# Two-layer hybrid block: attention, gated linear attention, convolution module and feed-forward

A Trainium2 kernel in raw Bass, and a series of changes to it. Each change is traced through the code, then its result is given.

SP streams weight units through two `w_raw` slots; ACT and DVE split each into high and low parts, and PE forms each unit's product from three high/low terms in PSUM slots 0 and 1. ACT and DVE evacuate the slots, Pool sums squares and moves caches and biases, and the other PSUM banks hold means, transposes and attention work. In the projection phase, PE's `qk_mean` writes a mean square into `sum_ps(s)`, ACT's `evac_rest` takes its root into the single buffer `sumsq`, and DVE's `evac_rest` takes the reciprocal and scales one tile of `proj`. Five queues run independently, with most weight loops written as `Fori`. All order between engines comes from counting semaphores such as `gemm_done`, `slot_free`, `qk_ms`, `qk_std` and `qk_norm`.

## The inputs

The reference program's inputs, by name, type and shape:

~~~text
x_prompt: float32 [1, 512, 1024]
x_sample: float32 [1, 32, 1024]
cache_a_k: float32 [1, 1, 256, 8, 64]
cache_a_v: float32 [1, 1, 256, 8, 64]
state_b: float32 [1, 1, 4, 64, 128]
cache_c: float32 [1, 1, 30, 1024]
norm_mix_g: float32 [2, 1024]
norm_ffn_g: float32 [2, 1024]
w_in_ab: float32 [1, 1024, 3088]
a_q_norm_g: float32 [1, 64]
a_k_norm_g: float32 [1, 64]
a_rel_bias: float32 [1, 8, 192]
b_gate_w_up: float32 [1, 16, 256]
b_gate_b: float32 [1, 256]
b_out_norm_g: float32 [1, 128]
w_out_ab: float32 [1, 1024, 1024]
c_w_pw1: float32 [1, 1024, 2048]
c_b_pw1: float32 [1, 2048]
c_w_dw: float32 [1, 31, 1024]
c_b_dw: float32 [1, 1024]
c_ln_g: float32 [1, 1024]
c_ln_b: float32 [1, 1024]
c_w_pw2: float32 [1, 1024, 1024]
c_b_pw2: float32 [1, 1024]
w_ffn_up: float32 [2, 1024, 4096]
w_ffn_down: float32 [2, 4096, 1024]
~~~

## The kernel

This version passes the check below. Parts that the changes do not touch are left out, as marked.

~~~python
from contextlib import ExitStack
import concourse.bass as bass
from concourse import mybir
F32 = mybir.dt.float32
F32R = mybir.dt.float32r
ACT = mybir.ActivationFunctionType
ALU = mybir.AluOpType
AX = mybir.AxisListType
P = 128
D = 1024
KT = D // P
SEQ, DEC = 512, 32
TOK = SEQ + DEC
HALF = TOK // 2
TT = SEQ // P
NF = 4 * D // D
CHUNK = 64
HA, DA = 8, 64
HB, DKB, DVB = 4, 64, 128
PAST = 256
NREL = 192
RANK = 16
CONV = 31
PAD = CONV - 1
CW = SEQ + PAD + DEC
FW = PAD + CW
EPS = 1e-6
NEG = -1e30
# ... lines 29 to 32 left out
U_END = U_FFN1 + 8 * NF
FFN_ORDER = [("up", 0)] + [s for c in range(1, NF) for s in (("up", c), ("down", c - 1))] + [("down", NF - 1)]
X_MIX0, X_CAT, X_FFN0, X_MIX1, X_PW2, X_FFN1 = (8 * n for n in range(6))
V_MIX, V_FFN, V_B1, V_BDW, V_LNG, V_LNB, V_B2, V_GB, V_ON, V_QG, V_KG = 0, 16, 32, 48, 56, 64, 72, 80, 82, 83, 84
V_N = 85
T_Q, T_K, T_V, T_QB, T_KB, T_VB, T_GB = 0, 4, 8, 12, 14, 16, 20
N_PROJ = 24
def tile0(u):
    return 8 + 2 * u + (2 if u >= U_PW2 else 0)
def levels():
    return [64 >> n for n in range(7)]
def hybrid_kernel(nc, x_prompt, x_sample, cache_a_k, cache_a_v, state_b, cache_c, norm_mix_g, norm_ffn_g,
# ... lines 45 to 49 left out
    def sb(stack, name, shape, dt=F32):
        return stack.enter_context(nc.sbuf_tensor(name, shape, dt))
    def sem(name):
        return ctx.enter_context(nc.semaphore(name))
# ... lines 54 to 67 left out
    w_dw = sb(ctx, "w_dw", [P, KT, CONV])
    cc_T = sb(ctx, "cc_T", [P, KT, PAD])
    gate_w = sb(ctx, "gate_w", [RANK, HB * DKB])
    state = sb(ctx, "state", [P, 2, DVB])
    state_s = sb(ctx, "state_s", [P, 2, DVB])
    sq = sb(ctx, "sq", [P, 2, CW])
    sumsq = sb(ctx, "sumsq", [P, TOK])
    rstd = sb(ctx, "rstd", [P, CW])
    xn = sb(ctx, "xn", [P, 3, TOK])
    small = sb(ctx, "small", [P, 16])
# ... lines 78 to 84 left out
    with ExitStack() as over:
        x_rows = sb(over, "x_rows", [P, TT + 1, D])
        dw_rows = sb(over, "dw_rows", [CONV, D])
        cc_rows = sb(over, "cc_rows", [PAD, D])
    with ExitStack() as over:
        v_rows = sb(over, "v_rows", [P, TT + 1, HA * DA])
# ... lines 91 to 100 left out
    with ExitStack() as over:
# ... lines 102 to 122 left out
        with ExitStack() as mix:
            glu = sb(mix, "glu", [P, KT, FW])
            cv = sb(mix, "cv", [P, KT, CW])
            sig = sb(mix, "sig", [P, 2, TOK])
            ccn = sb(mix, "ccn", [PAD, 2, D])
        y_rows = sb(over, "y_rows", [P, 2, TT + 1, P])
        y_fin = sb(over, "y_fin", [P, 2, TOK])
    bt = proj[:, T_V:T_V + 2, :]
    eb = proj[:, T_V + 2:T_V + 4, :]
    ps = ctx.enter_context(nc.psum_tensor("ps", [P, 8, 512], F32))
    rel_dram = nc.dram_tensor("rel_scratch", (HA, P, 640), F32, kind="Internal").ap()
    def slot(m):
        return ps[:, 2 * m:2 * m + 2, 0:HALF]
    def flat(m):
        return ps[:, 2 * m:2 * m + 2, :].rearrange("p a b -> p (a b)")
    def halves(ap):
        return ap.rearrange("p (a t) -> p a t", a=2)
    def sum_ps(n, w=HALF):
        return ps[:, 4 + 2 * n:6 + 2 * n, 0:w]
    def frames(c):
        return slice(c * P, c * P + (P if c < TT else DEC))
    def width(c):
        return P if c < TT else DEC
    x_landed = [sem(f"x_landed{c}") for c in range(TT + 1)]
    rows_landed = sem("rows_landed")
# ... lines 148 to 159 left out
    wlr_hi, wlr_lo = sem("wlr_hi"), sem("wlr_lo")
    qk_sq_a, qk_sq_v, qk_ms, qk_std, qk_norm = (sem(n) for n in ("qk_sq_a", "qk_sq_v", "qk_ms", "qk_std", "qk_norm"))
    rel_built, rel_stored, bias_landed, bias_ready = (sem(n) for n in (
        "rel_built", "rel_stored", "bias_landed", "bias_ready"))
# ... lines 164 to 175 left out
    ob_sq, ob_ms, ob_std, ob_cat = (sem(n) for n in ("ob_sq", "ob_ms", "ob_std", "ob_cat"))
    glu_edges, conv_step, conv_ready, cvmean, cv_centred, cv_sq, cv_var, cv_std, cv_norm, cv_silu = (
        sem(n) for n in ("glu_edges", "conv_step", "conv_ready", "cvmean", "cv_centred", "cv_sq",
                         "cv_var", "cv_std", "cv_norm", "cv_silu"))
    y_ready, y_T, y_stage = sem("y_ready"), sem("y_T"), sem("y_stage")
# ... lines 181 to 183 left out
    def sum_flat(n):
        return ps[:, 4 + 2 * n:6 + 2 * n, :].rearrange("p a b -> p (a b)")
    def keys(n):
        return (n % 5 + 1) * P if n % 5 < TT else PAST + DEC
    def kd_bank(n):
        return 6 - 2 * n
    def rows_group(g):
        if g < 15:
            c, kind = g // 3, g % 3
            M = width(c)
            return (k_rows, v_rows, vb_rows)[kind][0:M, c, :], ps[0:M, g % 4, :]
        q = g - 15
        return ck_T[:, 2 * q:2 * q + 2, :].rearrange("p a t -> p (a t)"), ps[:, g % 4, :]
    def ob_root(act, h):
        act.wait_ge(ob_ms, h + 1)
        if h >= 1:
            act.wait_ge(ob_cat, h)
        act.activation(halves(sumsq[:]), sum_ps(h % 2), ACT.Sqrt, bias=eps[:, 0:1]).then_inc(ob_std, 1)
    block = ctx.enter_context(nc.Block())
    def w_view(w):
        return w.rearrange("(k p) n -> p k n", p=P)
    @block.sync
    def _(sp):
        xp = x_prompt[0].rearrange("(c p) d -> c p d", p=P)
        for c in range(TT):
            sp.dma_start(x_rows[:, c, :], xp[c]).then_inc(x_landed[c], 16)
        sp.dma_start(x_rows[0:DEC, TT, :], x_sample[0]).then_inc(x_landed[TT], 16)
        def stream(u0, units, source, first=False):
            if first:
                for s in range(2):
                    sp.dma_start(w_raw[:, s], source(s)).then_inc(w_landed[s], 16)
            with sp.Fori(1 if first else 0, units // 2) as i:
                for s in range(2):
                    sp.wait_ge(w_lo, i * 2 + (u0 + s - 1))
                    sp.dma_start(w_raw[:, s], source(i * 2 + s)).then_inc(w_landed[s], 16)
        def columns(w, at=0):
            v = w_view(w)
            return lambda n: v[:, :, bass.ds(n * 256 + at, 256)]
        def ffn(layer, u0):
            for n, (way, c) in enumerate(FFN_ORDER):
                src = (columns(w_ffn_up[layer], c * D) if way == "up"
                       else columns(w_ffn_down[layer][c * D:(c + 1) * D, :]))
                stream(u0 + 4 * n, 4, src)
        stream(U_IN, 12, columns(w_in_ab[0]), first=True)
        stream(U_OUT, 4, columns(w_out_ab[0]))
        ffn(0, U_FFN0)
# ... lines 230 to 233 left out
        for k in range(KT):
            sp.wait_ge(y_stage, 2 * (k + 1))
            sp.dma_start(yp[:, :, k * P:(k + 1) * P], y_rows[:, k % 2, 0:TT, :]).then_inc(y_stored[k % 2], 16)
            sp.dma_start(y_sample[0][:, k * P:(k + 1) * P], y_rows[0:DEC, k % 2, TT, :])\
                .then_inc(y_stored[k % 2], 16)
        for n in range(2):
            sp.wait_ge(y_stored[n], 32 * (KT // 2))
    @block.gpsimd
    def _(pool):
        steps = [0]
        def own(ins):
            ins.then_inc(p_step, 1)
            steps[0] += 1
            pool.wait_ge(p_step, steps[0])
# ... lines 248 to 264 left out
            own(pool.memset(second, DKB ** -0.5))
            own(pool.affine_select(out=second, in_=second, compare_op=ALU.is_ge, fill=0.0, base=0,
                                   pattern=[[-2 * s, na], [0, s]], channel_multiplier=1))
            own(pool.affine_select(out=second, in_=second, compare_op=ALU.is_ge, fill=0.0, base=s - 1,
                                   pattern=[[2 * s, na], [0, s]], channel_multiplier=-1))
        pool.affine_select(out=masks[:, 7, :], in_=masks[:, 7, :], compare_op=ALU.not_equal, fill=DKB ** -0.5,
                           base=0, pattern=[[-1, P]], channel_multiplier=1).then_inc(consts, 1)
        pool.wait_ge(rel_built, 3)
        pool.dma_start(rel_dram, rel_u[:].to_broadcast((HA, P, 640))).then_inc(rel_stored, 16)
        pool.wait_ge(rel_stored, 16)
        def sum_squares(n, k, parity, first):
            pool.wait_ge(sq_ready, k + (8 * n + 1))
            if first:
                pool.tensor_copy(sumsq[:], sq[:, parity, 0:TOK]).then_inc(sumsq_step, 1)
            else:
                pool.wait_ge(sumsq_step, k + 8 * n)
                pool.tensor_tensor(sumsq[:], sumsq[:], sq[:, parity, 0:TOK], ALU.add).then_inc(sumsq_step, 1)
        def sum_all(n):
            sum_squares(n, 0, 0, True)
            for k in range(1, 4):
                sum_squares(n, k, k % 2, False)
            with pool.Fori(1, KT // 4) as i:
                for q in range(4):
                    sum_squares(n, i * 4 + q, q % 2, False)
        for k in range(KT):
            sum_squares(0, k, k % 2, k == 0)
        pool.wait_ge(qk_norm, 10)
        pool.wait_ge(lr_done, 1)
        pool.dma_start(ck_rows[:], cache_a_k[0, 0].rearrange("(a p) h d -> p a (h d)", p=P)).then_inc(late_landed, 16)
        pool.dma_start(cv_rows[:], cache_a_v[0, 0].rearrange("(a p) h d -> p a (h d)", p=P)).then_inc(late_landed, 16)
        def load_bias(h):
            src = bass.AP(tensor=rel_dram.tensor, offset=h * P * 640 + P - 1, ap=[[640 - 1, P], [1, 512]])
            pool.dma_start(bias[:, h % 2, :], src).then_inc(bias_landed, 16)
            pool.wait_ge(bias_landed, 16 * (h + 1))
            pool.memset(bias[0:CHUNK, h % 2, 512 - CHUNK:512], NEG).then_inc(bias_ready, 1)
        load_bias(0)
        load_bias(1)
        pool.wait_ge(rows_out[0], 8)
        pool.wait_ge(rows_out[1], 7)
        for rows, prompt, sample in ((k_rows, ak_prompt, ak_sample), (v_rows, av_prompt, av_sample)):
            pool.dma_start(prompt[0, 0].rearrange("(c p) h d -> p c (h d)", p=P), rows[:, 0:TT, :])\
                .then_inc(stored, 16)
            pool.dma_start(sample[0, 0].rearrange("t h d -> t (h d)"), rows[0:DEC, TT, :]).then_inc(stored, 16)
        for h in range(2, HA):
            pool.wait_ge(score_read, 5 * (h - 1))
            load_bias(h)
        pool.wait_ge(state_ready, 20)
        pool.dma_start(sb_prompt[0, 0].rearrange("(a b) k v -> (b k) a v", b=2), state[:]).then_inc(stored, 16)
        pool.dma_start(sb_sample[0, 0].rearrange("(a b) k v -> (b k) a v", b=2), state_s[:]).then_inc(stored, 16)
        sum_all(1)
        sum_all(2)
        pool.wait_ge(gemm_done, tile0(U_PW1))
        pool.memset(glu[:, :, 0:PAD], 0.0).then_inc(glu_edges, 1)
        pool.tensor_copy(glu[:, :, PAD + SEQ:PAD + SEQ + PAD], cc_T[:]).then_inc(glu_edges, 1)
        pool.wait_ge(slot_free[0], tile0(U_PW2) // 2)
        pool.wait_ge(slot_free[1], tile0(U_PW2) // 2)
        pool.dma_start(cc_prompt[0, 0], ccn[:, 0, :]).then_inc(stored, 16)
        pool.dma_start(cc_sample[0, 0], ccn[:, 1, :]).then_inc(stored, 16)
        sum_all(3)
        pool.wait_ge(stored, 16 * 8)
    @block.scalar
    def _(act):
        steps = [0]
        def own(ins):
            ins.then_inc(a_step, 1)
            steps[0] += 1
            act.wait_ge(a_step, steps[0])
        rows = lambda v: v.rearrange("a (r p) -> (a r) p", p=P)
        for at, n, src in ((V_MIX, 16, rows(norm_mix_g)), (V_FFN, 16, rows(norm_ffn_g)), (V_B1, 16, rows(c_b_pw1)),
                           (V_BDW, 8, rows(c_b_dw)), (V_LNG, 8, rows(c_ln_g)), (V_LNB, 8, rows(c_ln_b)),
                           (V_B2, 8, rows(c_b_pw2)), (V_GB, 2, rows(b_gate_b)), (V_ON, 1, b_out_norm_g)):
            act.dma_start(vec_rows[at:at + n, :], src).then_inc(rows_landed, 16)
        for at, src in ((V_QG, a_q_norm_g), (V_KG, a_k_norm_g)):
            for b in range(2):
                act.dma_start(vec_rows[at:at + 1, b * DA:(b + 1) * DA], src).then_inc(rows_landed, 16)
        act.dma_start(wlr[:], w_view(w_in_ab[0])[:, :, N_PROJ * P:N_PROJ * P + RANK]).then_inc(rows_landed, 16)
        act.dma_start(dw_rows[:], c_w_dw[0]).then_inc(rows_landed, 16)
        act.dma_start(cc_rows[:], cache_c[0, 0]).then_inc(rows_landed, 16)
        act.dma_start(gate_w[:], b_gate_w_up[0]).then_inc(rows_landed, 16)
        act.dma_start(rel[:], a_rel_bias[0]).then_inc(rows_landed, 16)
        act.dma_start(state_s[:], state_b[0, 0].rearrange("(a b) k v -> (b k) a v", b=2)).then_inc(rows_landed, 16)
        def split_hi(u, i, d):
            s = d % 2
            act.wait_ge(w_landed[s], i * 16 + 16 * (u // 2 + d // 2 + 1))
            if not (u == 0 and isinstance(i, int) and i == 0 and d < 2):
                act.wait_ge(gemm_done, i * 2 * 2 + (tile0(u + d - 2) + 2))
            act.activation(w_h[:, s], w_raw[:, s], ACT.Copy).then_inc(w_hi, 1)
        def phase(u0, units, evacuate, last=False):
            with act.Fori(0, units // 2) as i:
                for s in range(2):
                    split_hi(u0, i, s + 1)
                    evacuate(i, s)
        def square(n, k, parity, ready, at):
            act.wait_ge(ready, at)
            if not (n == 0 and isinstance(k, int) and k < 2):
                act.wait_ge(sumsq_step, k + (8 * n - 1))
            act.activation(sq[:, parity, 0:TOK], resid_tile(k), ACT.Square).then_inc(sq_ready, 1)
        def resid_tile(k):
            return resid[:, k, :] if isinstance(k, int) else \
                resid[:, bass.ds(k, 1), :].rearrange("p o t -> p (o t)")
        act.wait_ge(rows_landed, 16 * 19)
        act.wait_ge(consts, 1)
        act.activation(wlr_h[:, :, 0:RANK], wlr[:], ACT.Copy).then_inc(wlr_hi, 1)
        for k in range(KT):
            square(0, k, k % 2, slot_free[k % 2], k // 2 + 1)
        split_hi(0, 0, 0)
        def norm(n, x0):
            act.wait_ge(ms_ready, n + 1)
            act.activation(halves(sumsq[:]), sum_ps(0), ACT.Sqrt, bias=eps[:, 0:1]).then_inc(std_ready, 1)
            for k in range(KT):
                act.wait_ge(xn_ready, 8 * n + k + 1)
                act.activation(x_h[:, k, :], xn[:, k % 3, :], ACT.Copy).then_inc(xh_ready, 1)
        norm(0, X_MIX0)
        def proj_tile(t):
            return proj[:, bass.ds(t, 1), :].rearrange("p o (a t) -> p (o a) t", a=2)
        def evac_qk(i, s):
            act.wait_ge(gemm_done, i * 4 + (tile0(s) + 1))
            act.activation(proj_tile(i * 4 + 2 * s), slot(0), ACT.Copy)
            act.activation(qk_sq[:, bass.ds(i * 4 + 2 * s, 1), :].rearrange("p o (a t) -> p (o a) t", a=2),
                           slot(0), ACT.Square).then_inc(slot_free[0], 1)
        def evac_rest(i, s):
            act.wait_ge(gemm_done, i * 4 + (tile0(4 + s) + 1))
            act.activation(proj_tile(i * 4 + (8 + 2 * s)), slot(0), ACT.Copy).then_inc(slot_free[0], 1)
            act.wait_ge(qk_ms, i * 2 + (s + 1))
            act.wait_ge(qk_norm, i * 2 + (s + 2))
            act.activation(halves(sumsq[:]), sum_ps(s), ACT.Sqrt, bias=eps[:, 0:1]).then_inc(qk_std, 1)
        phase(0, 4, evac_qk)
        phase(4, 8, evac_rest)
        act.wait_ge(lr_done, 1)
        act.activation(halves(lr[:]), ps[0:RANK, 4:6, 0:HALF], ACT.Copy).then_inc(lr_ready, 1)
        act.wait_ge(slot_free[1], tile0(U_OUT) // 2)
        act.activation(proj[:, T_GB:T_GB + 4, :], proj[:, T_GB:T_GB + 4, :], ACT.Silu).then_inc(silu_done, 1)
        for g in range(0, 17, 2):
            act.wait_ge(rows_T, g + 1)
            dst, src = rows_group(g)
            act.activation(dst, src, ACT.Copy).then_inc(rows_out[0], 1)
        for n in range(2):
            act.wait_ge(gate_done, n + 1)
            if n:
                act.wait_ge(gate_ln, 2)
            own(act.activation(halves(gl_a[:]), sum_ps(n), ACT.Abs, bias=vecs[:, V_GB + n:V_GB + n + 1]))
            act.activation(gl_a[:], gl_a[:], ACT.Exp, scale=-1.0).then_inc(gate_abs, 1)
            act.wait_ge(gate_abs, n + 1)
            act.activation(gl_a[:], gl_a[:], ACT.Ln, bias=1.0).then_inc(gate_ln, 1)
            act.wait_ge(gate_ln, 2 * n + 2)
        for n in range(2):
            act.wait_ge(bt_ready, 5 * (n + 1))
            act.activation(eb[:, n, :], bt[:, n, :], ACT.Exp, scale=1.0 / 16).then_inc(eb_ready, 1)
        def exp_scores(n):
            M, nk = width(n % 5), keys(n)
            act.wait_ge(nmax_ready, n + 1)
            act.activation(prob[0:M, n % 3, 0:nk], prob[0:M, n % 3, 0:nk], ACT.Exp, bias=small[0:M, 4 + n % 3:5 + n % 3],
                           accum_out=small[0:M, 8 + n % 3:9 + n % 3]).then_inc(exp_done, 1)
# ... lines 418 to 428 left out
        def copy_o(n):
            h, c = n // 5, n % 5
            b = h % 2 * DA
            act.wait_ge(o_done, n + 1)
            act.activation(proj[b:b + DA, T_Q + h // 2, frames(c)], ps[b:b + DA, 4 + n % 2, 0:width(c)],
                           ACT.Copy).then_inc(o_copied, 1)
# ... lines 435 to 444 left out
        for n in range(2):
            act.wait_ge(kd_T, n + 1)
            src = kd_bank(n)
            act.activation(kd_rows[:, 0:TT, n * P:(n + 1) * P], ps[:, src, :].rearrange("p (c f) -> p c f", f=P),
                           ACT.Copy)
            act.activation(kd_rows[0:DEC, TT, n * P:(n + 1) * P], ps[0:DEC, src + 1, 0:P], ACT.Copy)\
                .then_inc(kd_rows_ready, 1)
        for n in range(2):
            act.wait_ge(lev_diff, n + 1)
            act.activation(lev[:, 0:2, 0:SEQ], lev[:, 0:2, 0:SEQ], ACT.Exp, scale=1.0 / 16)
            act.activation(lev[:, 2:7, :], lev[:, 2:7, :], ACT.Exp, scale=1.0 / 16).then_inc(lev_exp, 1)
            for m in (range(9) if n == 0 else range(9, 20)):
# ... lines 457 to 480 left out
        def squares_of(n, u0):
            def evacuate(i, s):
                for m in range(2):
                    square(n, i * 4 + (2 * s + m), m, slot_free[m], i * 2 + (tile0(u0 + s) // 2 + 1))
            return evacuate
        phase(U_OUT, 4, squares_of(1, U_OUT))
        norm(1, X_FFN0)
        def hidden(layer, c, u0):
            base = 4 * 8 * layer + 8 * c
            def evacuate(i, s):
                for m in range(2):
                    act.wait_ge(gemm_done, i * 4 + (tile0(u0 + s) + m + 1))
                    act.activation(halves(relu[:, m, :]), slot(m), ACT.Relu).then_inc(slot_free[m], 1)
                    act.wait_ge(relu2_done, i * 4 + (base + 2 * s + m + 1))
                    act.activation(hid_h[c % 2][:, bass.ds(i * 4 + (2 * s + m), 1), :].rearrange("p o t -> p (o t)"),
                                   relu2[:, m, :], ACT.Copy).then_inc(hidh_done, 1)
            return evacuate
        def ffn(layer, u0, last):
            for n, (way, c) in enumerate(FFN_ORDER):
                u = u0 + 4 * n
                if way == "up":
                    phase(u, 4, hidden(layer, c, u))
                elif c < NF - 1:
                    phase(u, 4, lambda i, s: None)
                else:
                    last(u)
        ffn(0, U_FFN0, lambda u: phase(u, 4, squares_of(2, u)))
        norm(2, X_MIX1)
        def gate(i, s):
            act.wait_ge(gemm_done, i * 4 + (tile0(U_PW1 + s) + 1))
            act.activation(halves(sig[:, s, :]), slot(0), ACT.Sigmoid,
                           bias=vecs[:, bass.ds(i * 2 + (V_B1 + 8 + s), 1)]).then_inc(slot_free[0], 1)
        phase(U_PW1, 8, gate)
        act.wait_ge(gemm_done, tile0(U_PW2) - 1)
        act.activation(ccn[:, 0, :], flat(0)[0:PAD, :], ACT.Copy).then_inc(slot_free[0], 1)
        for k in range(KT):
            act.wait_ge(cv_centred, k + 1)
            if k >= 2:
                act.wait_ge(cv_var, k - 1)
            act.activation(sq[:, k % 2, :], cv[:, k, :], ACT.Square).then_inc(cv_sq, 1)
        act.wait_ge(cv_var, KT)
        act.activation(rstd[:].rearrange("p (a t) -> p a t", a=2), sum_ps(1, CW // 2), ACT.Sqrt,
                       bias=eps[:, 0:1]).then_inc(cv_std, 1)
        for k in range(KT):
            act.wait_ge(cv_norm, k + 1)
            if k >= 3:
                act.wait_ge(xl_ready, X_PW2 + k - 2)
            for to, of in ((slice(0, SEQ), slice(0, SEQ)), (slice(SEQ, TOK), slice(SEQ + PAD, CW))):
                ins = act.activation(xn[:, k % 3, to], cv[:, k, of], ACT.Silu, scale=vecs[:, V_LNG + k:V_LNG + k + 1],
                                     bias=vecs[:, V_LNB + k:V_LNB + k + 1])
            ins.then_inc(cv_silu, 1)
            act.wait_ge(cv_silu, k + 1)
            act.activation(x_h[:, k, :], xn[:, k % 3, :], ACT.Copy).then_inc(xh_ready, 1)
        phase(U_PW2, 4, squares_of(3, U_PW2))
        norm(3, X_FFN1)
        act.wait_ge(stored, 16 * 8)
        def y_out(u):
            for i in range(2):
                for s in range(2):
                    if u + 2 * i + s + 1 < U_END:
                        split_hi(u, i, s + 1)
                    for m in range(2):
                        k = 4 * i + 2 * s + m
                        act.wait_ge(y_T, k + 1)
                        if k >= 2:
                            act.wait_ge(y_stored[k % 2], 32 * (k // 2))
                        b = sum_flat(k % 2)
                        act.activation(y_rows[:, k % 2, 0:TT, :], b[:, 0:SEQ].rearrange("p (c f) -> p c f", f=P),
                                       ACT.Copy).then_inc(y_stage, 1)
                        act.activation(y_rows[0:DEC, k % 2, TT, :], b[0:DEC, 512:512 + P], ACT.Copy)\
                            .then_inc(y_stage, 1)
        ffn(1, U_FFN1, y_out)
    @block.tensor
    def _(pe):
# ... lines 555 to 560 left out
        for k in range(KT):
            ins = pe.transpose(ps[:, 6, k * PAD:(k + 1) * PAD], cc_rows[:, k * P:(k + 1) * P], ident[0:PAD, 0:PAD])
        ins.then_inc(vec_T, 1)
        for k in range(KT):
            if k >= 2:
                pe.wait_ge(slot_free[k % 2], k // 2)
            for c in range(TT + 1):
                if k == 0:
                    pe.wait_ge(x_landed[c], 16)
                M = width(c)
                ins = pe.transpose(flat(k % 2)[:, c * P:c * P + M], x_rows[0:M, c, k * P:(k + 1) * P],
                                   ident[0:M, 0:M])
            ins.then_inc(gemm_done, 1)
        def mean_of(dst, src, w, n=HALF, start=True, stop=True):
            for a in range(2):
                ins = pe.matmul(dst[:, a, :], w[:], src[:, a * n:(a + 1) * n], start=start, stop=stop)
            return ins
        def norm(n):
            pe.wait_ge(sumsq_step, 8 * (n + 1))
            mean_of(sum_ps(0), sumsq, mean_d).then_inc(ms_ready, 1)
        def tile(s, m, xh, xl, ready=None):
            for k in range(KT):
                if ready:
                    ready(k)
                w = slice(m * P, (m + 1) * P)
                for q, (a, b) in enumerate(((w_h, xh), (w_h, xl), (w_l, xh))):
                    for t in range(2):
                        ins = pe.matmul(ps[:, 2 * m + t, 0:HALF], a[:, s, k, w], b[:, k, t * HALF:(t + 1) * HALF],
                                        start=(k == 0 and q == 0), stop=(k == KT - 1 and q == 2))
            ins.then_inc(gemm_done, 1)
        def unit(u0, i, s, xh, xl, ready=None):
            pe.wait_ge(w_lo, i * 2 + (u0 + s + 1))
            for m in range(2):
                pe.wait_ge(slot_free[m], i * 2 + tile0(u0 + s) // 2)
                tile(s, m, xh, xl, ready if s == 0 and m == 0 else None)
        def project(u0, units, xh, xl, x0=None, before=lambda i, s: None, after=lambda i, s: None):
            ready = None if x0 is None else (lambda k: pe.wait_ge(xl_ready, x0 + k + 1))
            with pe.Fori(0, units // 2) as i:
                for s in range(2):
                    before(i, s)
                    unit(u0, i, s, xh, xl, ready)
                    after(i, s)
        norm(0)
        project(0, 4, x_h, x_l, X_MIX0)
        def qk_mean(i, s):
            if s == 0:
                pe.wait_ge(slot_free[0], tile0(4) // 2)
            else:
                pe.wait_ge(qk_sq_v, 4)
            pe.wait_ge(qk_norm, i * 2 + (s + 1))
            src = qk_sq[:, bass.ds(i * 2 + s, 1), :].rearrange("p o t -> p (o t)")
            mean_of(sum_ps(s), src, mean_ha).then_inc(qk_ms, 1)
        project(4, 8, x_h, x_l, before=qk_mean)
        pe.wait_ge(wlr_lo, 1)
        pe.wait_ge(qk_std, 8)
        for k in range(KT):
            for q, (a, b) in enumerate(((wlr_h, x_h), (wlr_h, x_l), (wlr_l, x_h))):
                for t in range(2):
                    ins = pe.matmul(ps[:, 4 + t, 0:HALF], a[:, k, :], b[:, k, t * HALF:(t + 1) * HALF],
                                    start=(k == 0 and q == 0), stop=(k == KT - 1 and q == 2))
        ins.then_inc(lr_done, 1)
        pe.wait_ge(slot_free[0], tile0(U_OUT) // 2)
        pe.wait_ge(slot_free[1], tile0(U_OUT) // 2)
        pe.wait_ge(qk_norm, 10)
        for g in range(17):
            if g >= 4:
                pe.wait_ge(rows_out[g % 2], (g - 4) // 2 + 1)
            if g == 15:
                pe.wait_ge(late_landed, 32)
            for n in range(4):
                if g < 15:
                    c = g // 3
                    src = proj[:, (T_K, T_V, T_VB)[g % 3] + n, frames(c)]
                    ins = pe.transpose(ps[0:width(c), g % 4, n * P:(n + 1) * P], src, ident[:])
                else:
                    f = 2 * (g - 15) + n // 2
                    ins = pe.transpose(ps[:, g % 4, n * P:(n + 1) * P], ck_rows[:, n % 2, f * P:(f + 1) * P], ident[:])
            ins.then_inc(rows_T, 1)
        pe.wait_ge(lr_ready, 1)
        for n in range(2):
            mean_of(sum_ps(n), lr, gate_w[:, n * P:(n + 1) * P]).then_inc(gate_done, 1)
        def scores(n):
            h, c = n // 5, n % 5
            b, M = h % 2 * DA, width(c)
            if n >= 2:
                pe.wait_ge(score_read, n - 1)
            q = proj[b:b + DA, T_Q + h // 2, frames(c)]
            k = proj[b:b + DA, T_K + h // 2, :]
            if c < TT:
                ins = pe.matmul(ps[0:M, n % 2, 0:keys(n)], q, k[:, 0:keys(n)], start=True, stop=True)
            else:
                pe.matmul(ps[0:M, n % 2, 0:PAST], q, ck_T[b:b + DA, h // 2, :], start=True, stop=True)
                ins = pe.matmul(ps[0:M, n % 2, PAST:PAST + DEC], q, k[:, SEQ:TOK], start=True, stop=True)
            ins.then_inc(score_done, 1)
        def key_tiles(n):
            return [(j, min(P, keys(n) - j * P)) for j in range((keys(n) + P - 1) // P)]
        def turn(n):
            M = width(n % 5)
            pe.wait_ge(prob_ready, n + 1)
            if n >= 2:
                pe.wait_ge(probT_ready, n - 1)
            for j, w in key_tiles(n):
                ins = pe.transpose(ps[0:w, 2 + n % 2, j * M:(j + 1) * M], prob[0:M, n % 3, j * P:j * P + w],
                                   ident[0:M, 0:M])
            ins.then_inc(probT_done, 1)
# ... lines 666 to 690 left out
        for n in range(2):
            pe.wait_ge(kd_ready, n + 1)
            for c in range(TT + 1):
                M = width(c)
# ... lines 695 to 697 left out
        def head_of(m):
            return 2 * (m // 10) + m % 2, m % 10 // 2, m % 2 * DKB
        def pairs(m):
            h, c, b = head_of(m)
            M = width(c)
# ... lines 703 to 706 left out
            for n in range(0 if c < TT else 2, 8):
                l = lev[b:b + DKB, n, frames(c)] if n < 7 else proj[b:b + DKB, T_KB + h // 2, frames(c)]
                r = l if n < 7 else proj[b:b + DKB, T_QB + h // 2, frames(c)]
                at = 2 * (m % 2) + n // 4
                ins = pe.matmul(ps[0:M, at, n % 4 * P:n % 4 * P + M], l, r, start=True, stop=True)
            ins.then_inc(pairs_done, 1)
        def outputs(m):
            h, c, b = head_of(m)
            M = width(c)
            if m >= 2:
                pe.wait_ge(state_ready, m - 1)
            pe.matmul(ps[b:b + DKB, 6 + m % 2, 0:DVB], kd_rows[0:M, c, h * DKB:(h + 1) * DKB],
                      vb_rows[0:M, c, h * DVB:(h + 1) * DVB], start=True, stop=True).then_inc(kv_done, 1)
            pe.wait_ge(pair_ready, m + 1)
            if m >= 2:
                pe.wait_ge(ob_ready, m - 1)
            o = ps[:, 4 + m % 2, 0:M]
            ins = pe.matmul(o, vb_rows[0:M, c, h * DVB:(h + 1) * DVB], pair[0:M, m % 2, 0:M], start=True, stop=(c == 0))
            if c:
                st = state if c < TT else state_s
                ins = pe.matmul(o, st[b:b + DKB, h // 2, :], qe[b:b + DKB, h // 2, frames(c)], start=False, stop=True)
            ins.then_inc(ob_done, 1)
        pe.wait_ge(kd_rows_ready, 2)
# ... lines 730 to 760 left out
        for n in range(2):
            at = SEQ if n == 0 else SEQ + PAD + DEC
            for k in range(KT):
                ins = pe.transpose(flat(n)[0:PAD, k * P:(k + 1) * P], glu[:, k, at:at + PAD], ident[:])
            ins.then_inc(gemm_done, 1)
        for k in range(KT):
            pe.wait_ge(conv_ready, k + 1)
            ins = mean_of(sum_ps(0, CW // 2), cv[:, k, :], mean_d, CW // 2, k == 0, k == KT - 1)
        ins.then_inc(cvmean, 1)
        for k in range(KT):
            pe.wait_ge(cv_sq, k + 1)
            mean_of(sum_ps(1, CW // 2), sq[:, k % 2, :], mean_d, CW // 2, k == 0, k == KT - 1).then_inc(cv_var, 1)
        project(U_PW2, 4, x_h, x_l, X_PW2)
        norm(3)
        def last_down(u, h, l):
            def rows_of(k):
                pe.wait_ge(y_ready, k + 1)
                if k >= 2:
                    pe.wait_ge(y_stage, 2 * (k - 1))
                for c in range(TT + 1):
                    ins = pe.transpose(sum_flat(k % 2)[0:width(c), c * P:(c + 1) * P], y_fin[:, k % 2, frames(c)],
                                       ident[:])
                ins.then_inc(y_T, 1)
            for i in range(2):
                for s in range(2):
                    pe.wait_ge(w_lo, u + 2 * i + s + 1)
                    for m in range(2):
                        k = 4 * i + 2 * s + m
                        pe.wait_ge(slot_free[m], tile0(u + 2 * i + s) // 2)
                        tile(s, m, h, l)
                        if k >= 1:
                            rows_of(k - 1)
            rows_of(KT - 1)
        ffn(1, U_FFN1, X_FFN1, last_down)
    @block.vector
    def _(dve):
        steps = [0]
        def own(ins):
            ins.then_inc(v_step, 1)
            steps[0] += 1
            dve.wait_ge(v_step, steps[0])
        dve.engine_nop().then_inc(hidl_done, 2)
        dve.engine_nop().then_inc(qk_norm, 2)
        dve.wait_ge(rows_landed, 16 * 19)
        near = 384 + NREL - 1
        dve.tensor_copy(rel_u[:, 0, 0:383], rel[:, NREL - 1:NREL].to_broadcast((HA, 383))).then_inc(rel_built, 1)
        dve.tensor_copy(rel_u[:, 0, 383:near], rel[:, ::-1]).then_inc(rel_built, 1)
        dve.tensor_copy(rel_u[:, 0, near:640], rel[:, 0:1].to_broadcast((HA, 640 - near))).then_inc(rel_built, 1)
        dve.wait_ge(vec_T, 1)
        own(dve.tensor_copy(vecs[:], ps[:, 4, 0:V_N]))
        for k in range(4):
            dve.tensor_scalar(g_qk[:, k:k + 1], vecs[:, V_QG:V_QG + 1], DA ** -0.5, None, ALU.mult)
            dve.tensor_copy(g_qk[:, 4 + k:5 + k], vecs[:, V_KG:V_KG + 1])
        dve.wait_ge(vec_T, 2)
        dve.tensor_copy(w_dw[:].rearrange("p k c -> p (k c)"), ps[:, 5, 0:KT * CONV])
        dve.wait_ge(vec_T, 3)
        dve.tensor_copy(cc_T[:].rearrange("p k c -> p (k c)"), ps[:, 6, 0:KT * PAD]).then_inc(vec_ready, 1)
        dve.wait_ge(wlr_hi, 1)
        dve.tensor_tensor(wlr_l[:, :, 0:RANK], wlr[:], wlr_h[:, :, 0:RANK].bitcast(F32), ALU.subtract)\
            .then_inc(wlr_lo, 1)
        for k in range(KT):
            dve.wait_ge(gemm_done, k + 1)
            dve.tensor_copy(resid[:, k, :], flat(k % 2)[:, 0:TOK]).then_inc(slot_free[k % 2], 1)
        def split_lo(u, i, d):
            s = d % 2
            dve.wait_ge(w_hi, i * 2 + (u + d + 1))
            dve.tensor_tensor(w_l[:, s], w_raw[:, s], w_h[:, s].bitcast(F32), ALU.subtract).then_inc(w_lo, 1)
        def phase(u0, units, evacuate):
            with dve.Fori(0, units // 2) as i:
                for s in range(2):
                    split_lo(u0, i, s + 1)
                    evacuate(i, s)
        def lo(k, x0, src):
            dve.wait_ge(xh_ready, x0 + k + 1)
            dve.tensor_tensor(x_l[:, k, :], src, x_h[:, k, :].bitcast(F32), ALU.subtract).then_inc(xl_ready, 1)
# ... lines 836 to 850 left out
        def at(tensor, t):
            return tensor[:, bass.ds(t, 1), :].rearrange("p o t -> p (o t)")
        def evac_qk(i, s):
            dve.wait_ge(gemm_done, i * 4 + (tile0(s) + 2))
            t = i * 4 + (2 * s + 1)
            dve.tensor_copy(halves(at(proj, t)), slot(1)).then_inc(slot_free[1], 1)
            dve.wait_ge(slot_free[1], i * 2 + (tile0(s) // 2 + 1))
            dve.tensor_tensor(at(qk_sq, t), at(proj, t), at(proj, t), ALU.mult).then_inc(qk_sq_v, 1)
        def evac_rest(i, s):
            dve.wait_ge(gemm_done, i * 4 + (tile0(4 + s) + 2))
            dve.tensor_copy(halves(at(proj, i * 4 + (8 + 2 * s + 1))), slot(1)).then_inc(slot_free[1], 1)
            t = i * 2 + s
            dve.wait_ge(qk_std, t + 1)
            dve.reciprocal(rstd[:, 0:TOK], sumsq[:]).then_inc(rstd_ready, 1)
            dve.wait_ge(rstd_ready, t + 2)
            dve.scalar_tensor_tensor(out=at(proj, t), in0=at(proj, t), scalar=g_qk[:, bass.ds(t, 1)],
                                     in1=rstd[:, 0:TOK], op0=ALU.mult, op1=ALU.mult).then_inc(qk_norm, 1)
        phase(0, 4, evac_qk)
        phase(4, 8, evac_rest)
# ... lines 870 to 874 left out
        for n in range(2):
# ... lines 876 to 883 left out
            dve.wait_ge(bt_ready, 5 * (n + 1))
            dve.engine_nop().then_inc(gate_min, 1)
        def biased(n):
            h, c = n // 5, n % 5
# ... lines 888 to 900 left out
        def normalised(n):
            M, nk = width(n % 5), keys(n)
            dve.wait_ge(exp_done, n + 1)
            own(dve.reciprocal(small[0:M, 12 + n % 3:13 + n % 3], small[0:M, 8 + n % 3:9 + n % 3]))
            dve.tensor_scalar(prob[0:M, n % 3, 0:nk], prob[0:M, n % 3, 0:nk], small[0:M, 12 + n % 3:13 + n % 3], None,
                              ALU.mult).then_inc(prob_ready, 1)
# ... lines 907 to 913 left out
        for n in range(2):
            for seg, w in ((slice(0, SEQ), P), (slice(SEQ, TOK), DEC)):
                b = bt[:, n, seg].rearrange("p (c t) -> p c t", t=w)
                ins = dve.tensor_tensor(kd[:, n, seg].rearrange("p (c t) -> p c t", t=w),
# ... lines 918 to 928 left out
        def by_level(n):
            for l, s in enumerate(levels()):
                cols = slice(0, SEQ if s > 16 else TOK)
                split = lambda t: t[:, cols].rearrange("p (a h c) -> p a h c", h=2, c=s)
                yield s, split(lev[:, l, :]), split(bt[:, n, :]), split(proj[:, T_KB + n, :]), \
                    split(proj[:, T_QB + n, :])
        def mask_pairs(m):
# ... lines 936 to 940 left out
            if m >= 2:
                dve.wait_ge(ob_done, m - 1)
            dve.engine_nop().then_inc(masked_done, 1)
            dve.tensor_reduce(pair[0:M, m % 2, 0:M], masked[0:M, m % 2, l0:8, 0:M].rearrange("p l i -> p i l"), AX.X,
                              ALU.add).then_inc(pair_ready, 1)
# ... lines 946 to 998 left out
        def hidden(layer, c, u0):
            base = 32 * layer + 8 * c
            def evacuate(i, s):
                for m in range(2):
                    t = i * 4 + (2 * s + m)
                    dve.wait_ge(slot_free[m], i * 2 + (tile0(u0 + s) // 2 + 1))
                    dve.wait_ge(hidl_done, t + base + 1)
                    dve.tensor_tensor(relu2[:, m, :], relu[:, m, :], relu[:, m, :], ALU.mult).then_inc(relu2_done, 1)
                    dve.wait_ge(hidh_done, t + (base + 1))
                    dve.tensor_tensor(at(hid_l[c % 2], t), relu2[:, m, :], at(hid_h[c % 2], t).bitcast(F32),
                                      ALU.subtract).then_inc(hidl_done, 1)
            return evacuate
        def ffn(layer, u0, last):
            for n, (way, c) in enumerate(FFN_ORDER):
                u = u0 + 4 * n
                if way == "up":
                    phase(u, 4, hidden(layer, c, u))
                elif c < NF - 1:
                    phase(u, 4, add_resid(u))
                else:
                    last(u)
# ... lines 1020 to 1022 left out
        norm(2, X_MIX1, V_MIX + 8)
        dve.wait_ge(glu_edges, 2)
        def glu_conv(i, s):
            m = i * 2 + s
            dve.wait_ge(slot_free[0], m + (tile0(U_PW1) // 2 + 1))
            dve.wait_ge(gemm_done, i * 4 + (tile0(U_PW1 + s) + 2))
            u = at(glu, m)
            for to, ps_part, frames_ in ((PAD, ps[:, 2, 0:HALF], slice(0, HALF)),
                                         (PAD + HALF, ps[:, 3, 0:SEQ - HALF], slice(HALF, SEQ)),
                                         (2 * PAD + SEQ, ps[:, 3, SEQ - HALF:HALF], slice(SEQ, TOK))):
                n = frames_.stop - frames_.start
                ins = dve.scalar_tensor_tensor(out=u[:, to:to + n], in0=ps_part,
                                               scalar=vecs[:, bass.ds(m + V_B1, 1)], in1=sig[:, s, frames_],
                                               op0=ALU.add, op1=ALU.mult)
# ... lines 1037 to 1040 left out
            for t in range(CONV):
                tap = w[:, bass.ds(m * CONV + t, 1)]
                src = u[:, t:t + CW]
                if t == 0:
                    ins = dve.tensor_scalar(y, src, tap, vecs[:, bass.ds(m + V_BDW, 1)], ALU.mult, ALU.add)
# ... lines 1046 to 1050 left out
        dve.wait_ge(gemm_done, tile0(U_PW2))
        dve.tensor_copy(ccn[:, 1, :], flat(1)[0:PAD, :]).then_inc(slot_free[1], 1)
        dve.wait_ge(cvmean, 1)
        for k in range(KT):
            y = cv[:, k, :].rearrange("p (a t) -> p a t", a=2)
            dve.scalar_tensor_tensor(out=y, in0=sum_ps(0, CW // 2), scalar=-1.0, in1=y, op0=ALU.mult, op1=ALU.add)\
                .then_inc(cv_centred, 1)
        dve.wait_ge(cv_std, 1)
# ... lines 1059 to 1067 left out
        def y_out(u):
            for i in range(2):
                for s in range(2):
                    if u + 2 * i + s + 1 < U_END:
                        split_lo(u, i, s + 1)
                    for m in range(2):
# ... lines 1074 to 1079 left out
                        dve.wait_ge(y_ready, k + 1)
                        dve.engine_nop().then_inc(slot_free[m], 1)
        ffn(1, U_FFN1, y_out)
    ctx.close()
_INS = ["x_prompt", "x_sample", "cache_a_k", "cache_a_v", "state_b", "cache_c", "norm_mix_g", "norm_ffn_g",
# ... lines 1085 to 1087 left out
_OUTS = [("y_prompt", (1, 512, 1024)), ("y_sample", (1, 32, 1024)),
# ... lines 1089 to 1092 left out
def kernel(**inputs):
# ... lines 1094 to 1098 left out
    for name in _INS:
# ... lines 1100 to 1104 left out
        args[name] = nc.dram_tensor(f"in_{name}", a.shape, mybir.dt.from_np(a.dtype), kind="ExternalInput").ap()
    for name, shape in _OUTS:
        args[name] = nc.dram_tensor(f"out_{name}", shape, F32, kind="ExternalOutput").ap()
# ... lines 1108 to 1111 left out
~~~

## The check

Each version is built for the chip and then run in the instruction-level simulator with its race detector on. The run must end, and the outputs must be finite and agree with the reference within bounds. A version can fail by a data race (a PSUM bank conflict among them), a semaphore race, a deadlock, NaN or inf, wrong values, a read of memory that it has not written, or a refusal by the build. The simulator fills memory that was never written with NaN and refuses most reads of bytes that still belong to an earlier tile.

## Change 1, to the kernel above

~~~diff
--- before.py
+++ after.py
@@ -316,6 +316,7 @@
         pool.wait_ge(gemm_done, tile0(U_PW1))
         pool.memset(glu[:, :, 0:PAD], 0.0).then_inc(glu_edges, 1)
         pool.tensor_copy(glu[:, :, PAD + SEQ:PAD + SEQ + PAD], cc_T[:]).then_inc(glu_edges, 1)
+        pool.memset(glu[:, :, FW - 2:FW], 0.0).then_inc(glu_edges, 1)
         pool.wait_ge(slot_free[0], tile0(U_PW2) // 2)
         pool.wait_ge(slot_free[1], tile0(U_PW2) // 2)
         pool.dma_start(cc_prompt[0, 0], ccn[:, 0, :]).then_inc(stored, 16)
@@ -386,7 +387,9 @@
             act.wait_ge(gemm_done, i * 4 + (tile0(4 + s) + 1))
             act.activation(proj_tile(i * 4 + (8 + 2 * s)), slot(0), ACT.Copy).then_inc(slot_free[0], 1)
             act.wait_ge(qk_ms, i * 2 + (s + 1))
-            act.wait_ge(qk_norm, i * 2 + (s + 2))
+            if s == 0:
+                pass
+            act.wait_ge(qk_norm, i * 2 + s)
             act.activation(halves(sumsq[:]), sum_ps(s), ACT.Sqrt, bias=eps[:, 0:1]).then_inc(qk_std, 1)
         phase(0, 4, evac_qk)
         phase(4, 8, evac_rest)
@@ -607,7 +610,8 @@
                 pe.wait_ge(slot_free[0], tile0(4) // 2)
             else:
                 pe.wait_ge(qk_sq_v, 4)
-            pe.wait_ge(qk_norm, i * 2 + (s + 1))
+            if True:
+                pe.wait_ge(qk_std, i * 2)
             src = qk_sq[:, bass.ds(i * 2 + s, 1), :].rearrange("p o t -> p (o t)")
             mean_of(sum_ps(s), src, mean_ha).then_inc(qk_ms, 1)
         project(4, 8, x_h, x_l, before=qk_mean)
@@ -621,7 +625,7 @@
         ins.then_inc(lr_done, 1)
         pe.wait_ge(slot_free[0], tile0(U_OUT) // 2)
         pe.wait_ge(slot_free[1], tile0(U_OUT) // 2)
-        pe.wait_ge(qk_norm, 10)
+        pe.wait_ge(qk_norm, 8)
         for g in range(17):
             if g >= 4:
                 pe.wait_ge(rows_out[g % 2], (g - 4) // 2 + 1)
@@ -800,7 +804,6 @@
             steps[0] += 1
             dve.wait_ge(v_step, steps[0])
         dve.engine_nop().then_inc(hidl_done, 2)
-        dve.engine_nop().then_inc(qk_norm, 2)
         dve.wait_ge(rows_landed, 16 * 19)
         near = 384 + NREL - 1
         dve.tensor_copy(rel_u[:, 0, 0:383], rel[:, NREL - 1:NREL].to_broadcast((HA, 383))).then_inc(rel_built, 1)
~~~

The change drops DVE's opening increment of `qk_norm` by 2, lowers two waits on it, makes `qk_mean` wait on `qk_std`, and adds a Pool memset of the last two `glu` columns. Two things are to be checked: whether every remaining wait on `qk_norm`, Pool's included, asks for a count it reaches, and whether the new memset is ordered against DVE's writes and reads of those `glu` columns.

With `dve.engine_nop().then_inc(qk_norm, 2)` gone, `qk_norm` is raised by the `scalar_tensor_tensor` of DVE's `evac_rest`: 4 trips of 2, so 8. ACT's `i * 2 + s` asks for 7 at most and PE's `pe.wait_ge(qk_norm, 8)` for 8. Pool's `pool.wait_ge(qk_norm, 10)` is unchanged and asks for 10.

Pool therefore stands ahead of the `ck_rows` and `cv_rows` loads, which each add 16 to `late_landed`. At g = 15 PE meets `pe.wait_ge(late_landed, 32)` with that count at 0. `rows_T` stays at 15, while ACT at g = 16 asks for 17. ACT waits for PE, PE for Pool, and Pool for two increments that no engine makes: a deadlock.

FW is 604, so the new memset writes columns 602 and 603. The third part of `glu_conv` writes columns 572 to 603, and `dve.wait_ge(glu_edges, 2)` is met by the two older Pool instructions. No printed wait orders the memset against that write. This second fault lies behind Pool's stuck wait, so the deadlock is met first.

Verdict: it deadlocks.

Result: the version deadlocked.

~~~text
DeadlockException: Deadlock detected!
simulate(): machine quiescent with 44 timeline(s) still parked — deadlock:
  core 0 I-1120: parked on SemWait { wait: SyncWait { sync_type: semaphore, id: 147, ant_name: Some("rows_T"), wait_mode: sem_ge_imm, wait_value: Some(17), wait_reg: None }, receive_overhead_ns: 8 }
  core 0 I-1122: parked on DeviceAcquire { device: Engine { engine: Activation, component: WAIT_STAGE }, role: OTHER, parts: DeviceParts { mask: 65535, mode: 0 } }
  core 0 I-1124: parked on DeviceAcquire { device: Engine { engine: Activation, component: WAIT_STAGE }, role: OTHER, parts: DeviceParts { mask: 65535, mode: 0 } }
  core 0 I-1126: parked on DeviceAcquire { device: Engine { engine: Activation, component: WAIT_STAGE }, role: OTHER, parts: DeviceParts { mask: 65535, mode: 0 } }
[cut]
~~~

## Change 2, to the kernel above

~~~diff
--- before.py
+++ after.py
@@ -288,7 +288,7 @@
                     sum_squares(n, i * 4 + q, q % 2, False)
         for k in range(KT):
             sum_squares(0, k, k % 2, k == 0)
-        pool.wait_ge(qk_norm, 10)
+        pool.wait_ge(qk_norm, 8)
         pool.wait_ge(lr_done, 1)
         pool.dma_start(ck_rows[:], cache_a_k[0, 0].rearrange("(a p) h d -> p a (h d)", p=P)).then_inc(late_landed, 16)
         pool.dma_start(cv_rows[:], cache_a_v[0, 0].rearrange("(a p) h d -> p a (h d)", p=P)).then_inc(late_landed, 16)
@@ -386,7 +386,9 @@
             act.wait_ge(gemm_done, i * 4 + (tile0(4 + s) + 1))
             act.activation(proj_tile(i * 4 + (8 + 2 * s)), slot(0), ACT.Copy).then_inc(slot_free[0], 1)
             act.wait_ge(qk_ms, i * 2 + (s + 1))
-            act.wait_ge(qk_norm, i * 2 + (s + 2))
+            if s == 0:
+                pass
+            act.wait_ge(qk_norm, i * 2 + s)
             act.activation(halves(sumsq[:]), sum_ps(s), ACT.Sqrt, bias=eps[:, 0:1]).then_inc(qk_std, 1)
         phase(0, 4, evac_qk)
         phase(4, 8, evac_rest)
@@ -525,7 +527,7 @@
             act.wait_ge(cv_norm, k + 1)
             if k >= 3:
                 act.wait_ge(xl_ready, X_PW2 + k - 2)
-            for to, of in ((slice(0, SEQ), slice(0, SEQ)), (slice(SEQ, TOK), slice(SEQ + PAD, CW))):
+            for to, of in ((slice(0, SEQ), slice(0, SEQ)), (slice(SEQ, TOK), slice(SEQ + PAD, SEQ + PAD + DEC))):
                 ins = act.activation(xn[:, k % 3, to], cv[:, k, of], ACT.Silu, scale=vecs[:, V_LNG + k:V_LNG + k + 1],
                                      bias=vecs[:, V_LNB + k:V_LNB + k + 1])
             ins.then_inc(cv_silu, 1)
@@ -621,7 +623,7 @@
         ins.then_inc(lr_done, 1)
         pe.wait_ge(slot_free[0], tile0(U_OUT) // 2)
         pe.wait_ge(slot_free[1], tile0(U_OUT) // 2)
-        pe.wait_ge(qk_norm, 10)
+        pe.wait_ge(qk_norm, 8)
         for g in range(17):
             if g >= 4:
                 pe.wait_ge(rows_out[g % 2], (g - 4) // 2 + 1)
@@ -800,7 +802,6 @@
             steps[0] += 1
             dve.wait_ge(v_step, steps[0])
         dve.engine_nop().then_inc(hidl_done, 2)
-        dve.engine_nop().then_inc(qk_norm, 2)
         dve.wait_ge(rows_landed, 16 * 19)
         near = 384 + NREL - 1
         dve.tensor_copy(rel_u[:, 0, 0:383], rel[:, NREL - 1:NREL].to_broadcast((HA, 383))).then_inc(rel_built, 1)
~~~

The change removes DVE's opening increment of `qk_norm` by 2, lowers the Pool, `evac_rest` and pre-transpose waits by 2, and respells a `cv` slice end. Two things are to be checked: whether ACT's wait in `evac_rest` still keeps `sumsq` intact until DVE's reciprocal has read it, and whether the `qk_norm` count awaited in `qk_mean` can be reached before that mean is issued.

Number the normalisations t = 2i + s. ACT's Sqrt t overwrites `sumsq`, which DVE's reciprocal t - 1 reads. Normalisation t - 1 waits on `rstd_ready`, which that reciprocal raises, and then brings `qk_norm` to t, now counted from 0. ACT's wait `i * 2 + s` asks for exactly t, so the reciprocal has finished and `sumsq` is safe. The respelled slice ends at 512 + 30 + 32 = 574, which is CW.

`qk_mean` still has `pe.wait_ge(qk_norm, i * 2 + (s + 1))`, and `project` calls it through `before(i, s)` ahead of `unit`. At i = 0, s = 0 it asks for 1 while the count is 0. The first increment is DVE's normalisation 0, whose `evac_rest` first waits for `gemm_done` at tile0(4) + 2 = 18.

The 8 opening transpose groups and 8 tiles of units 0 to 3 leave `gemm_done` at 16; tiles 17 and 18 belong to the unit PE has not issued. PE waits for DVE and DVE for PE. ACT waits for 17 and Pool for `qk_norm` 8, so neither can break the circle: a deadlock.

Verdict: it deadlocks.

Result: the version deadlocked.

~~~text
DeadlockException: Deadlock detected!
simulate(): machine quiescent with 5 timeline(s) still parked — deadlock:
  Core 0: PE waits for DVE, DVE waits for PE.
  The program has branches, so an instruction said to be still to come may never run.
  Core 0: PE is stuck at I-12435 (FusedRegOps, just before kernel.py:578): qk_norm (Sem134) is 0 and must be >= 1. DVE I-8927 (TensorScalarPtr, kernel.py:867) would add 1, but comes 6 instructions after I-12463, where DVE is stuck; 1 more instruction would add to it.
  Core 0: DVE is stuck at I-12463 (FusedRegOps, just before kernel.py:862): gemm_done (Sem114) is 16 and must be >= 18. PE I-3237 (Matmult, kernel.py:590) would add 1, but comes 53 instructions after I-12435, where PE is stuck; 85 more instructions would add to it.
[cut]
~~~

## Change 3, to the kernel above

This one passes the check and is taken as given; later changes start from it.

~~~diff
--- before.py
+++ after.py
@@ -288,7 +288,7 @@
                     sum_squares(n, i * 4 + q, q % 2, False)
         for k in range(KT):
             sum_squares(0, k, k % 2, k == 0)
-        pool.wait_ge(qk_norm, 10)
+        pool.wait_ge(qk_norm, 8)
         pool.wait_ge(lr_done, 1)
         pool.dma_start(ck_rows[:], cache_a_k[0, 0].rearrange("(a p) h d -> p a (h d)", p=P)).then_inc(late_landed, 16)
         pool.dma_start(cv_rows[:], cache_a_v[0, 0].rearrange("(a p) h d -> p a (h d)", p=P)).then_inc(late_landed, 16)
~~~

## Change 4, on top of change 3

~~~diff
--- before.py
+++ after.py
@@ -386,7 +386,9 @@
             act.wait_ge(gemm_done, i * 4 + (tile0(4 + s) + 1))
             act.activation(proj_tile(i * 4 + (8 + 2 * s)), slot(0), ACT.Copy).then_inc(slot_free[0], 1)
             act.wait_ge(qk_ms, i * 2 + (s + 1))
-            act.wait_ge(qk_norm, i * 2 + (s + 2))
+            if s == 0:
+                pass
+            act.wait_ge(qk_norm, i * 2 + s)
             act.activation(halves(sumsq[:]), sum_ps(s), ACT.Sqrt, bias=eps[:, 0:1]).then_inc(qk_std, 1)
         phase(0, 4, evac_qk)
         phase(4, 8, evac_rest)
@@ -607,7 +609,8 @@
                 pe.wait_ge(slot_free[0], tile0(4) // 2)
             else:
                 pe.wait_ge(qk_sq_v, 4)
-            pe.wait_ge(qk_norm, i * 2 + (s + 1))
+            if True:
+                pe.wait_ge(qk_std, i * 2)
             src = qk_sq[:, bass.ds(i * 2 + s, 1), :].rearrange("p o t -> p (o t)")
             mean_of(sum_ps(s), src, mean_ha).then_inc(qk_ms, 1)
         project(4, 8, x_h, x_l, before=qk_mean)
@@ -621,7 +624,7 @@
         ins.then_inc(lr_done, 1)
         pe.wait_ge(slot_free[0], tile0(U_OUT) // 2)
         pe.wait_ge(slot_free[1], tile0(U_OUT) // 2)
-        pe.wait_ge(qk_norm, 10)
+        pe.wait_ge(qk_norm, 8)
         for g in range(17):
             if g >= 4:
                 pe.wait_ge(rows_out[g % 2], (g - 4) // 2 + 1)
@@ -800,7 +803,6 @@
             steps[0] += 1
             dve.wait_ge(v_step, steps[0])
         dve.engine_nop().then_inc(hidl_done, 2)
-        dve.engine_nop().then_inc(qk_norm, 2)
         dve.wait_ge(rows_landed, 16 * 19)
         near = 384 + NREL - 1
         dve.tensor_copy(rel_u[:, 0, 0:383], rel[:, NREL - 1:NREL].to_broadcast((HA, 383))).then_inc(rel_built, 1)
~~~

The change removes DVE's opening increment of `qk_norm` by 2, lowers the waits on it in ACT's `evac_rest` and before PE's row transposes by 2, and makes `qk_mean` wait on `qk_std`. Two things are to be checked: whether every remaining `qk_norm` wait matches the new count, and whether `qk_std` at `i * 2` shows that ACT has read `sum_ps(s)` before `mean_of` overwrites it.

DVE's `evac_rest` raises `qk_norm` once per normalisation t = 2i + s, 4 trips of 2, so to 8. Pool and PE each ask for 8, which is all eight normalisations. ACT's Sqrt t asks for `i * 2 + s` = t, which normalisation t - 1 supplies after waiting on `rstd_ready` for its reciprocal. `sumsq` has thus been read before Sqrt t overwrites it, and every count is reachable.

Mean t writes `sum_ps(s)`: banks 4 and 5 for s = 0, banks 6 and 7 for s = 1. The last reader there is Sqrt t - 2, which brings `qk_std` to t - 1: 2i - 1 for s = 0 and 2i for s = 1. ACT's queue is strict FIFO (the Trainium skill, "PSUM — Partial Sum Buffer"), so `i * 2` covers both. At i = 0, `slot_free[0]` at 8 includes ACT's `evac_qk` squares, queued behind the Sqrt of `norm(0, X_MIX0)`, and `qk_sq_v` at 4 follows DVE's `cc_T` copy out of bank 6.

The count 2i needs Sqrt 2i - 1, which asks for mean 2i - 1, normalisation 2i - 2 and the first tile of projection unit 2i + 3. The tiles and means these rest on precede PE's wait, so no circle forms.

Verdict: it passes the check.

Result: the version passed the check.
